# Expert output scatter reworked: unweighted selection, per-slot routing weight, split-precision matmuls and new PSUM banks

A Trainium2 kernel in raw Bass, reviewed for correctness before it was run.

## The reference

~~~python
import jax, jax.numpy as jnp
from jax import lax
import numpy as np
D_MODEL = 1024
BATCH = 1
SEQ = 256
DEPTH = 2
D_MIX = D_MODEL
MLA_HEADS = 8
NOPE_DIM = 64
ROPE_DIM = 32
V_DIM = 64
QK_DIM = NOPE_DIM + ROPE_DIM
Q_RANK = 256
KV_RANK = 128
MLA_WIDTH = MLA_HEADS * V_DIM
LRU_WIDTH = D_MIX - MLA_WIDTH
LRU_BLOCKS = 8
LRU_BLOCK = LRU_WIDTH // LRU_BLOCKS
CONV_WIDTH = 4
LRU_C = 8.0
IN_SPLITS = (Q_RANK, Q_RANK + KV_RANK, Q_RANK + KV_RANK + ROPE_DIM,
             Q_RANK + KV_RANK + ROPE_DIM + LRU_WIDTH)
IN_COLS = Q_RANK + KV_RANK + ROPE_DIM + 2 * LRU_WIDTH
D_FF = 2816
N_EXPERTS = 8
TOP_K = 2
D_FF_EXPERT = 3584
N_DENSE = (DEPTH + 1) // 2
N_MOE = DEPTH // 2
ROPE_THETA = 10000.0
Q_BLOCK = 128
EPS = 1e-6
kernel_name = "hymba_mla_rglru_moe_adaln_trunk"
def _rms(x, gain):
    xf = x.astype(jnp.float32)
    y = xf * lax.rsqrt(jnp.mean(xf * xf, axis=-1, keepdims=True) + EPS)
    return (y * gain.astype(jnp.float32)).astype(x.dtype)
def _rope(x, cos, sin):
    x1, x2 = jnp.split(x, 2, axis=-1)
    return jnp.concatenate([x1 * cos - x2 * sin, x1 * sin + x2 * cos], axis=-1)
def _modulate(c_act, w, b):
    m = (c_act @ w + b)[:, None, :]
    shift, scale, gate = jnp.split(m, 3, axis=-1)
    return shift, scale, gate
def _causal_attention(q, k, v, positions):
    B, S, H, _ = q.shape
    nb = S // Q_BLOCK
    qb = q.reshape(B, nb, Q_BLOCK, H, QK_DIM).transpose(1, 0, 2, 3, 4)
    pb = positions.reshape(B, nb, Q_BLOCK).transpose(1, 0, 2)
    scale = QK_DIM ** -0.5
    neg = jnp.finfo(jnp.float32).min
    def one_block(args):
        q_blk, p_blk = args
        s = jnp.einsum('bqhd,bkhd->bhqk', q_blk, k,
                       preferred_element_type=jnp.float32) * scale
        mask = positions[:, None, None, :] <= p_blk[:, None, :, None]
        p = jax.nn.softmax(jnp.where(mask, s, neg), axis=-1).astype(v.dtype)
        return jnp.einsum('bhqk,bkhd->bqhd', p, v)
    o = lax.map(one_block, (qb, pb))
    return o.transpose(1, 0, 2, 3, 4).reshape(B, S, H * V_DIM)
def _causal_conv(x, w, b):
    y = lax.conv_general_dilated(
        x, w[:, None, :].astype(x.dtype), window_strides=(1,),
        padding=[(CONV_WIDTH - 1, 0)], dimension_numbers=('NWC', 'WIO', 'NWC'),
        feature_group_count=x.shape[-1])
    return y + b
def _rglru(x, w_a, b_a, w_x, b_x, lam):
    B, S, _ = x.shape
    xb = x.reshape(B, S, LRU_BLOCKS, LRU_BLOCK)
    r = jax.nn.sigmoid((jnp.einsum('bsgi,gij->bsgj', xb, w_a).reshape(B, S, LRU_WIDTH) + b_a).astype(jnp.float32))
    i = jax.nn.sigmoid((jnp.einsum('bsgi,gij->bsgj', xb, w_x).reshape(B, S, LRU_WIDTH) + b_x).astype(jnp.float32))
    log_a = LRU_C * r * jax.nn.log_sigmoid(lam.astype(jnp.float32))
    a = jnp.exp(log_a)
    u = jnp.sqrt(-jnp.expm1(2.0 * log_a)) * (i * x.astype(jnp.float32))
    def combine(left, right):
        a1, b1 = left
        a2, b2 = right
        return a1 * a2, a2 * b1 + b2
    _, h = lax.associative_scan(combine, (a, u), axis=1)
    return h.astype(x.dtype)
def _hybrid_mixer(h, positions, cos, sin, w_in, latent_gain, w_q_up, w_kv_up, q_gain, k_gain,
                  conv_w, conv_b, w_a, b_a, w_x, b_x, lam, out_gain, w_out):
    B, S, _ = h.shape
    z = h @ w_in
    c_q, c_kv, k_r, x_rec, g_rec = jnp.split(z, IN_SPLITS, axis=-1)
    c_q = _rms(c_q, latent_gain[:Q_RANK])
    c_kv = _rms(c_kv, latent_gain[Q_RANK:])
    q = (c_q @ w_q_up).reshape(B, S, MLA_HEADS, QK_DIM)
    kv = (c_kv @ w_kv_up).reshape(B, S, MLA_HEADS, NOPE_DIM + V_DIM)
    k_nope, v = kv[..., :NOPE_DIM], kv[..., NOPE_DIM:]
    q_nope = _rms(q[..., :NOPE_DIM], q_gain[:NOPE_DIM])
    q_rope = _rope(_rms(q[..., NOPE_DIM:], q_gain[NOPE_DIM:]), cos[:, :, None, :], sin[:, :, None, :])
    k_nope = _rms(k_nope, k_gain[:NOPE_DIM])
    k_rope = _rope(_rms(k_r, k_gain[NOPE_DIM:]), cos, sin)
    qf = jnp.concatenate([q_nope, q_rope], axis=-1)
    kf = jnp.concatenate([k_nope, jnp.broadcast_to(k_rope[:, :, None, :], (B, S, MLA_HEADS, ROPE_DIM))], axis=-1)
    attn = _causal_attention(qf, kf, v, positions)
    xr = _causal_conv(x_rec, conv_w, conv_b)
    rec = _rglru(xr, w_a, b_a, w_x, b_x, lam) * jax.nn.gelu(g_rec)
    y = jnp.concatenate([_rms(attn, out_gain[:MLA_WIDTH]), _rms(rec, out_gain[MLA_WIDTH:])], axis=-1)
    return y @ w_out
def _swiglu(h, wg, wu, wd):
    return (jax.nn.silu(h @ wg) * (h @ wu)) @ wd
def _moe(h, w_router, wg, wu, wd):
    B, S, D = h.shape
    t = h.reshape(B * S, D)
    logits = (t @ w_router).astype(jnp.float32)
    top_val, top_idx = lax.top_k(logits, TOP_K)
    top_w = jax.nn.softmax(top_val, axis=-1)
    combine = jnp.sum(jax.nn.one_hot(top_idx, N_EXPERTS, dtype=jnp.float32) * top_w[..., None], axis=1)
    combine = combine.astype(t.dtype)
    out = jnp.zeros_like(t)
    for e in range(N_EXPERTS):
        out = out + combine[:, e:e + 1] * _swiglu(t, wg[e], wu[e], wd[e])
    return out.reshape(B, S, D)
def setup_inputs(seed: int = 0) -> dict:
    key = jax.random.key(seed)
    ks = jax.random.split(key, 32)
    f32 = jnp.float32
    def nrm(k, shape, fan_in):
        return jax.random.normal(k, shape, f32) * (fan_in ** -0.5)
    def gain(k, shape):
        return 1.0 + 0.02 * jax.random.normal(k, shape, f32)
    x = jax.random.normal(ks[0], (BATCH, SEQ, D_MODEL), f32)
    c = jax.random.normal(ks[1], (BATCH, D_MODEL), f32)
    offset = jax.random.randint(ks[2], (BATCH, 1), 0, 1024, dtype=jnp.int32)
    positions = offset + jnp.arange(SEQ, dtype=jnp.int32)[None, :]
    w_ada = jax.random.normal(ks[3], (DEPTH, 2, D_MODEL, 3 * D_MODEL), f32) * (0.1 * D_MODEL ** -0.5)
    gate_offset = jnp.concatenate([jnp.zeros((2 * D_MODEL,), f32), jnp.ones((D_MODEL,), f32)])
    b_ada = 0.02 * jax.random.normal(ks[4], (DEPTH, 2, 3 * D_MODEL), f32) + gate_offset
    norm_gain = gain(ks[5], (DEPTH, 2, D_MODEL))
    w_in = nrm(ks[6], (DEPTH, D_MODEL, IN_COLS), D_MODEL)
    latent_gain = gain(ks[7], (DEPTH, Q_RANK + KV_RANK))
    w_q_up = nrm(ks[8], (DEPTH, Q_RANK, MLA_HEADS * QK_DIM), Q_RANK)
    w_kv_up = nrm(ks[9], (DEPTH, KV_RANK, MLA_HEADS * (NOPE_DIM + V_DIM)), KV_RANK)
    q_gain = gain(ks[10], (DEPTH, QK_DIM))
    k_gain = gain(ks[11], (DEPTH, QK_DIM))
    conv_w = nrm(ks[12], (DEPTH, CONV_WIDTH, LRU_WIDTH), CONV_WIDTH)
    conv_b = 0.01 * jax.random.normal(ks[13], (DEPTH, LRU_WIDTH), f32)
    w_a = nrm(ks[14], (DEPTH, LRU_BLOCKS, LRU_BLOCK, LRU_BLOCK), LRU_BLOCK)
    b_a = 0.01 * jax.random.normal(ks[15], (DEPTH, LRU_WIDTH), f32)
    w_x = nrm(ks[16], (DEPTH, LRU_BLOCKS, LRU_BLOCK, LRU_BLOCK), LRU_BLOCK)
    b_x = 0.01 * jax.random.normal(ks[17], (DEPTH, LRU_WIDTH), f32)
    a8 = jax.random.uniform(ks[18], (DEPTH, LRU_WIDTH), f32, minval=0.9, maxval=0.999)
    a0 = a8 ** (1.0 / LRU_C)
    lru_lambda = jnp.log(a0) - jnp.log1p(-a0)
    out_gain = gain(ks[19], (DEPTH, D_MIX))
    w_out = nrm(ks[20], (DEPTH, D_MIX, D_MODEL), D_MIX)
    ffn_w_gate = nrm(ks[21], (N_DENSE, D_MODEL, D_FF), D_MODEL)
    ffn_w_up = nrm(ks[22], (N_DENSE, D_MODEL, D_FF), D_MODEL)
    ffn_w_down = nrm(ks[23], (N_DENSE, D_FF, D_MODEL), D_FF)
    router_w = nrm(ks[24], (N_MOE, D_MODEL, N_EXPERTS), D_MODEL)
    moe_w_gate = nrm(ks[25], (N_MOE, N_EXPERTS, D_MODEL, D_FF_EXPERT), D_MODEL)
    moe_w_up = nrm(ks[26], (N_MOE, N_EXPERTS, D_MODEL, D_FF_EXPERT), D_MODEL)
    moe_w_down = nrm(ks[27], (N_MOE, N_EXPERTS, D_FF_EXPERT, D_MODEL), D_FF_EXPERT)
    return {"x": x, "c": c, "positions": positions, "w_ada": w_ada, "b_ada": b_ada,
            "norm_gain": norm_gain, "w_in": w_in, "latent_gain": latent_gain, "w_q_up": w_q_up,
            "w_kv_up": w_kv_up, "q_gain": q_gain, "k_gain": k_gain, "conv_w": conv_w, "conv_b": conv_b,
            "w_a": w_a, "b_a": b_a, "w_x": w_x, "b_x": b_x, "lru_lambda": lru_lambda,
            "out_gain": out_gain, "w_out": w_out, "ffn_w_gate": ffn_w_gate, "ffn_w_up": ffn_w_up,
            "ffn_w_down": ffn_w_down, "router_w": router_w, "moe_w_gate": moe_w_gate,
            "moe_w_up": moe_w_up, "moe_w_down": moe_w_down}
def reference(x, c, positions, w_ada, b_ada, norm_gain, w_in, latent_gain, w_q_up, w_kv_up, q_gain,
              k_gain, conv_w, conv_b, w_a, b_a, w_x, b_x, lru_lambda, out_gain, w_out, ffn_w_gate,
              ffn_w_up, ffn_w_down, router_w, moe_w_gate, moe_w_up, moe_w_down):
    c_act = jax.nn.silu(c)
    inv_freq = ROPE_THETA ** (-jnp.arange(0, ROPE_DIM, 2, dtype=jnp.float32) / ROPE_DIM)
    ang = positions.astype(jnp.float32)[..., None] * inv_freq
    cos = jnp.cos(ang).astype(x.dtype)
    sin = jnp.sin(ang).astype(x.dtype)
    for l in range(DEPTH):
        shift, scale, gate = _modulate(c_act, w_ada[l, 0], b_ada[l, 0])
        h = _rms(x, norm_gain[l, 0]) * (1.0 + scale) + shift
        x = x + gate * _hybrid_mixer(h, positions, cos, sin, w_in[l], latent_gain[l], w_q_up[l],
                                     w_kv_up[l], q_gain[l], k_gain[l], conv_w[l], conv_b[l], w_a[l],
                                     b_a[l], w_x[l], b_x[l], lru_lambda[l], out_gain[l], w_out[l])
        shift, scale, gate = _modulate(c_act, w_ada[l, 1], b_ada[l, 1])
        h = _rms(x, norm_gain[l, 1]) * (1.0 + scale) + shift
        if l % 2 == 0:
            j = l // 2
            f = _swiglu(h, ffn_w_gate[j], ffn_w_up[j], ffn_w_down[j])
        else:
            j = l // 2
            f = _moe(h, router_w[j], moe_w_gate[j], moe_w_up[j], moe_w_down[j])
        x = x + gate * f
    return x
_drawn_inputs = setup_inputs
def setup_inputs(seed=0):
    import zlib
    import numpy as np
    out = dict(_drawn_inputs(seed))
    spreads = {}
    factors = {'k_gain': 2.852, 'b_a': 19.102, 'b_x': 6.325}
    for name, (base, spread) in spreads.items():
        noise = np.random.default_rng([zlib.crc32(name.encode()), seed]).standard_normal(out[name].shape)
        drawn = base * np.exp(spread * noise) if base else spread * noise
        out[name] = __import__('jax').numpy.asarray(drawn.astype(out[name].dtype))
    for name, factor in factors.items():
        out[name] = (out[name] * factor).astype(out[name].dtype)
    return out
~~~

## The kernel before

This version passed the check below.

Parts that the change does not touch are left out, as marked.

~~~python
from contextlib import ExitStack
import numpy as np
import concourse.bass as bass
from concourse import mybir
from concourse.alu_op_type import AluOpType as ALU
F32 = mybir.dt.float32
F32R = mybir.dt.float32r
I32 = mybir.dt.int32
U32 = mybir.dt.uint32
ACT = mybir.ActivationFunctionType
AX = mybir.AxisListType.X
P = 128
EPS = 1e-6
NEG = -1e30
GELU_A = 0.044715
GELU_B = float(np.sqrt(2.0 / np.pi))
FT = 2
EFT = 4
SLOTS = 7
SPLITS = 3
TWO_PI = 2.0 * np.pi
def cody_waite():
# ... lines 23 to 25 left out
def trunk(nc, x_in, c_in, pos_in, w_ada, b_ada, norm_gain, w_in, latent_gain, w_q_up, w_kv_up, q_gain, k_gain,
          conv_w, conv_b, w_a, b_a, w_x, b_x, lru_lambda, out_gain, w_out, ffn_gate, ffn_up, ffn_down,
          router_w, moe_gate, moe_up, moe_down, out):
    _, SEQ, D = x_in.shape
    DEPTH = w_ada.shape[0]
    IN_COLS = w_in.shape[2]
    Q_RANK = w_q_up.shape[1]
    KV_RANK = w_kv_up.shape[1]
    LRU = conv_w.shape[2]
    TAPS = conv_w.shape[1]
    QK = q_gain.shape[1]
    NOPE = 64
    ROPE = QK - NOPE
    HALF = ROPE // 2
    H = w_q_up.shape[2] // QK
    V = w_kv_up.shape[2] // H - NOPE
    RAW = Q_RANK + KV_RANK
    D_FF = ffn_gate.shape[2]
    NE = router_w.shape[2]
    D_FFE = moe_gate.shape[3]
    LAT = Q_RANK + KV_RANK + ROPE
    NT = SEQ // P
    KD = D // P
    LT = LRU // P
    FW = FT * P
    CHUNKS = D_FF // FW
    EW = EFT * P
    ECHUNKS = D_FFE // EW
    SCALE = float(QK) ** -0.5
# ... lines 55 to 57 left out
    with ExitStack() as ctx:
        def sb(name, cols, dt=F32):
            return ctx.enter_context(nc.sbuf_tensor(name, [P, cols], dt))
        def two_views(name, cols):
            with nc.sbuf_tensor(f"{name}_r", [P, cols], F32R) as rounded:
# ... lines 63 to 65 left out
        def sem(name):
            if name not in sems:
                sems[name] = ctx.enter_context(nc.semaphore(name))
            return sems[name]
        ps = ctx.enter_context(nc.psum_tensor("ps", [P, 8, 512], F32))
        PIECE = KD * EW
        HALFP = PIECE // 2
        arena = sb("arena", SLOTS * PIECE)
        CELL = 3 * D
        CELLS = SLOTS * PIECE // CELL
# ... lines 76 to 81 left out
        identr = ctx.enter_context(nc.sbuf_tensor("identr", [P, P], F32R))
# ... lines 83 to 132 left out
        PT = part(work, 5632, NT + 1, H, P)
# ... lines 134 to 152 left out
        f_tg = part(F, 0, FT * SEQ)
        f_hid = part(F, FT * SEQ, FT * SEQ)
        hh = part(tokensr, 0, KD, SEQ)
        hl = hTr
        fh = part(tokensr, KD * SEQ, 2, FT * SEQ)
        fl = part(Fr, 2 * FT * SEQ, 2, FT * SEQ)
        hTh = part(tokensr, 0, KD, P)
        hTl = part(tokensr, KD * P, KD, P)
        fTs = part(tokensr, 2 * KD * P, 2, EFT * P)
        hnat = part(F, 0, NT, D)
        e_tg = part(F, 2048, EW)
        e_hid = part(F, 2560, EW)
        fTs_last = part(Fr, 2048, 2, EFT * P)
        sel = part(F, 3072, NT, P)
        swT = part(F, 3328, NT * P)
        rowbuf = part(work, 12800, 512)
        cpad = part(work, 17728, KD, 63)
        pick = part(work, 18232, 8)
        gacc = lq.rearrange("p i n -> p (i n)")
        ynat = hT[:, 0:KD // 2, :].rearrange("p k n -> p (k n)")
        gate_cols = part(tokens, 0, KD, P)
        gate_row = hT[:, KD // 2:KD, :].rearrange("p k n -> p (k n)")
        pos_i = sb("pos_i", NT, I32)
        pos_f = sb("pos_f", NT)
        ivf = part(work, 2 * P, HALF)
        ang = part(work, 3 * P, 2, NT, HALF)
        angk = part(work, 4 * P, 2, NT, HALF)
        C0, NG, OG, LG, CW, CB, BA, BX, LM = 0, 8, 40, 56, 62, 94, 102, 110, 118
        SPLIT0, TOKENS = CELLS, CELLS + 2 * SPLITS * HALFP // CELL
        def place(cell, cols):
            if cell < CELLS:
                return arena[:, cell * CELL:cell * CELL + cols]
            if cell < TOKENS:
                return split[:, (cell - SPLIT0) * CELL:(cell - SPLIT0) * CELL + cols]
            return tokens[:, 0:cols]
        units = [("g", 0), ("u", 0)]
        for c in range(1, CHUNKS):
# ... lines 190 to 193 left out
        fills += [("win", 0, i, SPLIT0 + i, []) for i in range(4)]
        fills += [("gate", 0, i, None, [("ada_row", 6)] if i == 3 else []) for i in range(5)]
        fills += [("bias", 0, 0, None, [])]
        fills += [("small", 0, 0, None, [("wbd_zero", 1)])]
# ... lines 198 to 202 left out
        GATE = (((0, 1, 1, 2 * D), (1, 1, 2, 2 * D), (2, 1, TOKENS, 2 * D), (3, 3, 5, 0), (6, 2, 6, 0)),
                ((0, 3, 1, 0), (3, 3, 2, 0), (6, 2, 0, 0)))
        STEPS = [("gate", 0, k) for k in range(KD)] + [("ada", 1, k) for k in range(KD)]
        STEPS += [("gate", 1, k) for k in range(KD)] + [("ada", 2, k) for k in range(KD)]
        STEPS += [("ada", 3, k) for k in range(KD)]
        step = {name: n + 1 for n, name in enumerate(STEPS)}
        late = [("gate", 1, i, None, [("ada_step", step["ada", 1, KD - 1])] if i == 0 else [])
                for i in range(3)]
        late += [("ada", 2, k, (0, 1, 2, 1, 2, 1, 2, 1)[k],
# ... lines 212 to 241 left out
        NP = len(pieces)
        HP = 2 * NP
# ... lines 244 to 260 left out
        def wait_fill(eng, kind, a, i):
            cell, value = landed[kind, a, i]
            eng.wait_ge(late_sem(cell) if (kind, a) == ("ada", 2) else fill_sem(cell), value)
            return cell
        def ada_cols(a):
# ... lines 266 to 275 left out
        TABLE = 2 * NE + 1
        COUNT = 2 * TABLE
# ... lines 278 to 282 left out
        def piece_half(j):
            j = j % HP
            at = piece_slot(j // 2) * PIECE + (j % 2) * HALFP
            return arena[:, at:at + HALFP]
        def bank2(b, n=2):
            return ps[:, b:b + n, :].rearrange("p b n -> p (b n)")
        up_done = {c: 2 * pieces.index(("u", c)) + 1 for c in range(ECHUNKS)}
        turn_after = {up_done[c] + (2 if c < ECHUNKS - 1 else 1): c for c in range(ECHUNKS)}
        GATHER_AFTER = up_done[ECHUNKS - 1]
        SWT_AFTER = SPLIT_H_AFTER = GATHER_AFTER + 2
# ... lines 293 to 297 left out
        def _(sp):
# ... lines 299 to 362 left out
            AHEAD = (SPLITS + 1) // 2
# ... lines 364 to 373 left out
        def _(pool):
            g = nc.gpsimd
            g.memset(ident[:, :], 0.0).then_inc(sem("g0"), 1)
            g.memset(ones[:, :], 1.0).then_inc(sem("g0"), 1)
            g.memset(zero[:, :], 0.0).then_inc(sem("g0"), 1)
# ... lines 379 to 393 left out
            for l in range(DEPTH):
# ... lines 395 to 405 left out
                pool.wait_ge(sem("pad"), l + 1)
                g.memset(mark[:, 0:1], 0.0).then_inc(sem("wbd_zero"), 1)
                if l == 0:
                    for kind, a, k, cell, waits in late:
# ... lines 410 to 417 left out
            pool.wait_ge(sem("hnat_ps"), 1)
            g.memset(swT, 0.0).then_inc(sem("no_outputs"), 1)
            g.memset(ynat, 0.0).then_inc(sem("no_outputs"), 1)
            pool.wait_ge(sem("no_outputs"), 2)
            g.memset(mark[:, 3:4], 0.0).then_inc(sem("y_sb"), 1)
        @block.tensor
        def _(pe):
            mm = nc.tensor.matmul
            tr = nc.tensor.transpose
            def ada_rows(k):
# ... lines 428 to 431 left out
                last.then_inc(sem("ada_row"), 1)
            def row_columns(rows, bank):
                for i in range(4):
                    last = mm(ps[:, bank, 8 * i:8 * i + 8], rows[:, i * P:(i + 1) * P], pick, start=True, stop=True)
# ... lines 436 to 668 left out
            def experts():
                def behind_first_tile():
                    for i in range(SPLITS):
                        mm(ps[:, 0, 0:1], ident[:, :], zero[:, 0:1], start=True, stop=True).then_inc(sem("w_used"), 1)
                    ada_reduce(place(TOKENS, 3 * D), 3 * KD, 1, step["ada", 3, KD - 1])
                norm_transposes(3, behind_first_tile)
# ... lines 675 to 682 left out
                for t in range(NT):
                    for j in range(KD):
                        last = tr(ps[:, 2 * t + j // 4, (j % 4) * P:(j % 4 + 1) * P], hT[:, j, t * P:(t + 1) * P],
                                  ident[:, :])
                last.then_inc(sem("hnat_ps"), 1)
                pe.wait_ge(sem("chosen"), 1)
                mm(ps[:, 5, 0:NE], tri, rs[:, 0:NE], start=True, stop=True)
                mm(ps[:, 5, NE:2 * NE], ones[:, :], rs[:, 0:NE], start=True, stop=False)
                mm(ps[:, 5, NE:2 * NE], tri, rs[:, NE:2 * NE], start=False, stop=True)
                mm(ps[:, 5, 2 * NE:3 * NE], ones[:, :], rs[:, 0:NE], start=True, stop=False)
                mm(ps[:, 5, 2 * NE:3 * NE], ones[:, :], rs[:, NE:2 * NE], start=False, stop=True)\
                    .then_inc(sem("rank_ps"), 1)
                pe.wait_ge(sem("gate_cols"), 1)
                for j in range(KD):
                    last = mm(ps[:, 6 + j // 4, (j % 4) * P:(j % 4 + 1) * P], gate_cols[:, j, :], ident[:, :],
                              start=True, stop=True)
                last.then_inc(sem("gate_ps"), 1)
                pe.wait_ge(sem("hnat"), 2)
                pe.wait_ge(sem("meta"), 1)
                pe.wait_ge(sem("gate_row"), 1)
                gather(0)
                weights(0)
                passes = pe.value_load(meta[0:1, COUNT:COUNT + 1], min_val=NE, max_val=2 * NE)
                with pe.Fori(0, passes) as p:
                    one_pass(p)
                last_spread(passes)
            def gather(p):
                pe.wait_ge(sem("sel"), 2 * p + 1)
                for k in range(KD):
                    for t in range(NT):
                        last = mm(ps[:, 2 + k // 4, (k % 4) * P:(k % 4 + 1) * P], hnat[:, t, k * P:(k + 1) * P],
                                  sel[:, t, :], start=(t == 0), stop=(t == NT - 1))
                    if k % 4 == 3:
                        last.then_inc(sem("gath_ps"), 1)
            def weights(p):
                pe.wait_ge(sem("sel"), 2 * p + 2)
                for t in range(NT):
                    last = tr(ps[:, 7, t * P:(t + 1) * P], sel[:, t, :], ident[:, :])
                last.then_inc(sem("swT_ps"), 1)
            def spread(p, t):
                pe.wait_ge(sem("y_sb"), p + 1)
                if t == 0:
                    pe.wait_ge(sem("hT_lo"), 2 * p + 2)
                pe.wait_ge(sem("x_add"), 2 * p + t + 1)
                for half in range(2):
                    last = mm(ps[:, 2 + half, :], swT[:, t * P:(t + 1) * P], ynat[:, half * 512:(half + 1) * 512],
                              start=True, stop=True)
                last.then_inc(sem("spread_ps"), 1)
            def last_spread(p):
                pe.wait_ge(sem("y_sb"), p + 1)
                pe.wait_ge(sem("hT_lo"), 2 * p + 2)
                pe.wait_ge(sem("x_add"), 2 * p + 1)
                for t in range(NT):
                    for half in range(2):
                        mm(ps[:, 2 - 2 * t + half, :], swT[:, t * P:(t + 1) * P],
                           ynat[:, half * 512:(half + 1) * 512], start=True, stop=True)\
                            .then_inc(sem("last_ps"), 1)
            def one_pass(p):
                def triple(out_, xh, xl, at, n, first, last_):
                    b, c0 = at
                    h, lo = wh[:, b, c0:c0 + n], wl[:, b, c0:c0 + n]
                    mm(out_, xh, h, start=first, stop=False, skip_group_check=True)
                    mm(out_, xh, lo, start=False, stop=False, skip_group_check=True)
                    return mm(out_, xl, h, start=False, stop=last_, skip_group_check=True)
                for j in range(HP):
                    kind, c = pieces[j // 2]
                    half = j % 2
                    if kind == "g" and c == 0:
                        pe.wait_ge(sem("hT_lo"), 2 * p + half + 1)
                    if kind == "g" and c == 1 and half == 0:
                        pe.wait_ge(sem("x_add"), 2 * p + 3)
                    if kind == "d" and half == 0:
                        pe.wait_ge(sem("fT_lo"), p * ECHUNKS + c + 1)
                    pe.wait_ge(sem("w_lo"), p * HP + j + 1)
                    if kind == "d":
                        for f in range(EFT // 2):
                            ff = half * EFT // 2 + f
                            for n in range(2):
                                last = triple(ps[:, 4 + n, :], *(x_[:, ff * P:(ff + 1) * P] for x_ in fT_parts(c)),
                                              (j % SPLITS, f * D + n * 512), 512, c == 0 and ff == 0,
                                              c == ECHUNKS - 1 and ff == EFT - 1)
                    else:
                        for k in range(KD // 2):
                            kk = half * KD // 2 + k
                            last = triple(ps[:, 2 * (c % 2) + (kind == "u"), :], hTh[:, kk, :], hTl[:, kk, :],
                                          (j % SPLITS, k * EW), EW, kk == 0, kk == KD - 1)
                    last.then_inc(sem("w_used"), 1)
                    if j in (0, 2):
                        spread(p, j // 2)
                    if j == GATHER_AFTER:
                        gather(p + 1)
                    if j in turn_after:
                        c = turn_after[j]
                        pe.wait_ge(sem("e_hid"), p * ECHUNKS + c + 1)
                        if c == 1:
                            pe.wait_ge(sem("swT"), p + 1)
                        for f in range(EFT):
                            last = tr(ps[:, 6 + c % 2, f * P:(f + 1) * P], e_hid[:, f * P:(f + 1) * P], ident[:, :])
                        last.then_inc(sem("fT_ps"), 1)
                    if j == SWT_AFTER:
                        weights(p + 1)
            pe.wait_ge(sem("consts"), 1)
            pe.wait_ge(sem("rowsA_in"), 16 * 12)
            tr(ps[:, 0, 0:126], rowsA[0:126, :], ident[0:126, 0:126])
            tr(ps[0:QK, 0, 224:228], rowsC[0:4, :], ident[0:4, 0:4])
            tr(ps[:, 0, P:P + 96], rowsB[0:96, :], ident[0:96, 0:96]).then_inc(sem("cols_ps"), 1)
            pe.wait_ge(sem("cols_in"), 1)
            for l in range(DEPTH):
                mixer(l)
                if l == 0:
                    dense()
                else:
                    experts()
        @block.scalar
        def _(act):
            A = nc.scalar.activation
# ... lines 799 to 817 left out
            act.wait_ge(sem("cols_in"), 1)
            A(cact[:, :], colA[:, C0:C0 + KD], ACT.Tanh, scale=0.5).then_inc(sem("a_set"), 1)
            A(m2ls[:, :], colA[:, LM:LM + 8], ACT.Abs).then_inc(sem("a_set"), 1)
            act.wait_ge(sem("a_set"), 2)
# ... lines 822 to 824 left out
            act.wait_ge(sem("consts"), 3)
            A(identr[:, :], ident[:, :], ACT.Copy).then_inc(sem("a_set"), 1)
            A(maskr, mask, ACT.Copy).then_inc(sem("a_set"), 1)
            roots = [0]
            def root(n, at=0):
                roots[0] += 1
                act.wait_ge(sem("ms"), roots[0])
                A(rs[:, at:at + n], st[:, at:at + n], ACT.Sqrt).then_inc(sem("root"), 1)
            def norm(n, meanwhile=None):
                if n == 0:
# ... lines 835 to 840 left out
                if n == 0:
                    act.wait_ge(sem("ada_row"), KD)
                    A(rowbuf, ps[:, 7, :], ACT.Copy).then_inc(sem("row_sb"), 1)
                if meanwhile:
                    meanwhile()
# ... lines 846 to 858 left out
            def mixer(l):
# ... lines 860 to 868 left out
                act.wait_ge(sem("rec_ps"), 2 * l + 1)
                A(xp[:, :, TAPS - 1:], bank2(6).rearrange("p (i n) -> p i n", i=LT), ACT.Copy).then_inc(sem("xp"), 1)
                act.wait_ge(sem("xp"), l + 1)
                for i in range(LT):
# ... lines 873 to 875 left out
                act.wait_ge(sem("rec_ps"), 2 * l + 2)
                A(gr, bank2(0).rearrange("p (i n) -> p i n", i=LT), ACT.Copy).then_inc(sem("rec_sb"), 1)
                act.wait_ge(sem("rec_sb"), l + 1)
                A(lq, gr, ACT.Square).then_inc(sem("g_sq"), 1)
                def squares(t):
# ... lines 881 to 890 left out
                    A(v_sb[:, t, :].rearrange("p (h n) -> p h n", h=H), kv[:, :, NOPE:NOPE + V], ACT.Copy,
                      scale=rs[:, 33 + 3 * t:34 + 3 * t]).then_inc(sem("v"), 1)
                def turned_q(t, bq):
                    act.wait_ge(sem("qkT_ps"), 4 * l + 2 * t + 1)
                    A(qT[0:QK, :, t * P:(t + 1) * P], ps[0:QK, bq:bq + 2, :].rearrange("p b (h n) -> p (b h) n", h=4),
                      ACT.Copy, scale=gainc[0:QK, 4 + l:5 + l]).then_inc(sem("qT"), 1)
                squares(0)
                root(24)
# ... lines 899 to 933 left out
                act.wait_ge(sem("pT_ps"), 3 * l + 1)
                A(PT[:, 0, :, :].rearrange("p h n -> p (h n)"), bank2(4), ACT.Copy).then_inc(sem("pT_a"), 1)
                exps(1, s1, 6, SEQ, 0, list(range(0, 4)))
                exps(2, s1, 0, SEQ, 0, list(range(4, 8)))
                act.wait_ge(sem("pT_ps"), 3 * l + 3)
                A(PT[:, 1, 4:8, :].rearrange("p h n -> p (h n)"), ps[:, 6, :], ACT.Copy).then_inc(sem("pT_a"), 1)
                act.wait_ge(sem("lq_free"), l + 1)
                act.wait_ge(sem("lt"), 2 * l + 2)
# ... lines 942 to 958 left out
            def dense():
                def high(n):
                    kind, c = units[n]
                    act.wait_ge(sem(f"ffn_{kind}{c % 3}_in"), 16 * (c // 3 + 1))
                    if n >= SPLITS:
                        act.wait_ge(sem("f_wused"), n - SPLITS + 1)
                    A(wh[:, n % SPLITS, :], unit(kind, c), ACT.Copy).then_inc(sem("f_hi"), 1)
                norm(1, lambda: high(0))
                for half, ready in enumerate(("hT_act", "hT_dve")):
                    act.wait_ge(sem(ready), 2)
                    A(hh[:, 4 * half:4 * half + 4, :], hT[:, 4 * half:4 * half + 4, :], ACT.Copy)\
                        .then_inc(sem("hh"), 1)
                high(1)
                high(2)
                for n, (kind, c) in enumerate(units):
                    if kind == "u":
                        act.wait_ge(sem("f_wused"), n + 1)
                        A(f_tg, ps[:, 2 * (c % 2), :], ACT.Tanh, scale=0.5).then_inc(sem("f_tanh"), 1)
                        act.wait_ge(sem("f_hid"), c + 1)
                        A(fh[:, c % 2, :], f_hid, ACT.Copy).then_inc(sem("fh"), 1)
                    if n + SPLITS < len(units):
                        high(n + SPLITS)
                act.wait_ge(sem("f_wused"), len(units))
                gate_evac(1)
            def experts():
                norm(3, lambda: [high(0, j) for j in range(SPLITS)])
                act.wait_ge(sem("hnat_ps"), 1)
                A(hnat[:, 0, :], bank2(0), ACT.Copy).then_inc(sem("hnat"), 1)
                act.wait_ge(sem("w_dif"), 1)
                A(st[:, 8:10], st[:, 8:10], ACT.Exp).then_inc(sem("w_exp"), 1)
                act.wait_ge(sem("gate_ps"), 1)
                A(gate_row, bank2(6), ACT.Copy).then_inc(sem("gate_row"), 1)
                act.wait_ge(sem("meta"), 1)
                passes = act.value_load(meta[0:1, COUNT:COUNT + 1], min_val=NE, max_val=2 * NE)
                high_h(0)
                with act.Fori(0, passes) as p:
                    one_pass(p)
            def high(p, j):
                i = j // 2
                n = NP // SLOTS * p + i // SLOTS + 1
                act.wait_ge(sem(f"piece{piece_slot(i)}_in"), 16 * n)
                act.wait_ge(sem("w_used"), p * HP + j + 1)
                A(wh[:, j % SPLITS, :], piece_half(j), ACT.Copy).then_inc(sem("w_hi"), 1)
            def high_h(p):
                for half in range(2):
                    act.wait_ge(sem("gath_ps"), 2 * p + half + 1)
                    A(hTh[:, half * 4:half * 4 + 4, :].rearrange("p k n -> p (k n)"), ps[:, 2 + half, :], ACT.Copy)\
                        .then_inc(sem("hT_hi"), 1)
            def one_pass(p):
                for j in range(HP):
                    if j == 3:
                        act.wait_ge(sem("spread_ps"), 2 * p + 2)
                        act.wait_ge(sem("swT_ps"), p + 1)
                        A(swT, ps[:, 7, 0:NT * P], ACT.Copy).then_inc(sem("swT"), 1)
                    if j in silu_after:
                        c = silu_after[j]
                        act.wait_ge(sem("w_used"), p * HP + j + 1 + SPLITS)
                        A(e_tg, ps[:, 2 * (c % 2), :], ACT.Tanh, scale=0.5).then_inc(sem("e_tanh"), 1)
                    if j in turn_after:
                        act.wait_ge(sem("fT_ps"), p * ECHUNKS + turn_after[j] + 1)
                        A(fT_parts(turn_after[j])[0], ps[:, 6 + turn_after[j] % 2, :], ACT.Copy)\
                            .then_inc(sem("fT_hi"), 1)
                    if j == SPLIT_H_AFTER:
                        high_h(p + 1)
                    high(p, j + SPLITS)
            for l in range(DEPTH):
                mixer(l)
                if l == 0:
                    dense()
                else:
                    experts()
        @block.vector
        def _(dve):
# ... lines 1032 to 1038 left out
            def steps(kind, a, ks):
                for k in ks:
                    n = step[kind, a, k]
                    if kind == "ada":
                        w = place(wait_fill(dve, "ada", a, k), ada_cols(a))
                        acc = place(landed["ada", a, 0][0], ada_cols(a))
                    else:
                        if a == 0:
                            dve.wait_ge(sem("gate_in"), 16 * len(GATE[0]))
                        else:
                            dve.wait_ge(sem("late_gate_in"), 16 * len(GATE[1]))
                        k0, _, cell, at = [g for g in GATE[a] if g[0] <= k][-1]
# ... lines 1051 to 1065 left out
            def normalise(n, t):
                dve.wait_ge(sem("ss_n"), 2 * n + t + 1)
                rstd(1, 1.0 / D, t)
                if n == 0:
                    dve.wait_ge(sem("x_in"), 16)
                v.tensor_scalar(xn[:, t, :], x[:, t, :], rs[:, t:t + 1], None, ALU.mult).then_inc(sem("xn"), 1)
            dve.wait_ge(sem("cols_ps"), 1)
            dve.wait_ge(sem("g0"), 5)
# ... lines 1074 to 1081 left out
            link(v.tensor_tensor(cact[:, :], cact[:, :], colA[:, C0:C0 + KD], ALU.mult))
            v.tensor_copy(mark[:, 4:5], cact[:, 0:1]).then_inc(sem("setup"), 1)
            dve.wait_ge(sem("g0"), 5)
            v.tensor_copy(cpad[:, :, 31], cact[:, :]).then_inc(sem("cpad"), 1)
            dve.wait_ge(sem("consts"), 1)
            v.tensor_reduce(pick, ident.rearrange("p (g r) -> p r g", g=4)[:, 0:8, :], AX, ALU.add)\
                .then_inc(sem("cpad"), 1)
            for i in range(4):
# ... lines 1090 to 1103 left out
                if i == 1:
# ... lines 1105 to 1108 left out
                    for j in range(2):
# ... lines 1110 to 1121 left out
                        link(v.tensor_scalar(ang[:, j, :, :], ang[:, j, :, :], -3.1415925, 3.1415925, ALU.max, ALU.min))
                    v.tensor_copy(mark[:, 5:6], cact[:, 0:1]).then_inc(sem("ang"), 1)
                if i == 2:
                    dve.wait_ge(sem("a_set"), 4)
                    v.tensor_copy(mark[:, 6:7], cact[:, 0:1]).then_inc(sem("setup"), 1)
                if i == 3:
                    normalise(0, 0)
# ... lines 1129 to 1146 left out
            def gate_broadcast(a, bank):
                dve.wait_ge(sem("grow_ps"), a // 2 + 1)
                dve.wait_ge(sem("bias_in"), 16 * (a // 2 + 1))
                v.tensor_tensor(gate_home(a), bank2(bank), gate_home(a), ALU.add).then_inc(sem("gate_ok"), 1)
            def norm(n, meanwhile=None):
                if n == 2:
# ... lines 1153 to 1165 left out
            def residual(n):
# ... lines 1167 to 1170 left out
                dve.wait_ge(sem("yg_a"), 1)
                v.tensor_copy(mark[:, 7:8], cact[:, 0:1]).then_inc(sem("yg"), 1)
                dve.wait_ge(sem("res_ps"), 1)
                for t in range(NT):
                    v.tensor_tensor(x[:, t, :], x[:, t, :], bank2(2 * t), ALU.add).then_inc(sem("x_new"), 1)
                dve.wait_ge(sem("x_new"), 2 * n + 2)
            def bc(col, n):
# ... lines 1178 to 1193 left out
            def mixer(l):
# ... lines 1195 to 1216 left out
                dve.wait_ge(sem("root"), roots[0])
                v.reciprocal(rs[:, 32:38], rs[:, 40:46]).then_inc(sem("rl"), 1)
                dve.wait_ge(sem("rl"), l + 1)
                for t in range(NT):
# ... lines 1221 to 1353 left out
            def dense():
                def low(n):
                    dve.wait_ge(sem("f_hi"), n + 1)
                    v.tensor_tensor(wl[:, n % SPLITS, :], unit(*units[n]), wh[:, n % SPLITS, :].bitcast(F32),
                                    ALU.subtract).then_inc(sem("f_lo"), 1)
                norm(1, lambda: low(0))
                dve.wait_ge(sem("hT_dve"), 2)
# ... lines 1361 to 1389 left out
            def experts():
# ... lines 1391 to 1399 left out
                for t in range(NT):
# ... lines 1401 to 1412 left out
                    link(last)
                v.tensor_copy(mark[:, 10:11], cact[:, 0:1]).then_inc(sem("chosen"), 1)
                v.tensor_copy(mark[:, 11:12], cact[:, 0:1]).then_inc(sem("w_dif"), 1)
                dve.wait_ge(sem("hnat_ps"), 1)
                v.tensor_copy(hnat[:, 1, :], bank2(2)).then_inc(sem("hnat"), 1)
                dve.wait_ge(sem("w_exp"), 1)
                link(v.tensor_scalar(st[:, 10:12], st[:, 8:10], 1.0, None, ALU.add))
                link(v.reciprocal(st[:, 10:12], st[:, 10:12]))
                link(v.tensor_tensor(st[:, 8:10], st[:, 8:10], st[:, 10:12], ALU.mult))
                for t in range(NT):
                    one = part(F, 2584 + 64 * t, 2, 8)
                    link(v.tensor_scalar(one[:, 1, :], one[:, 1, :], st[:, 8 + t:9 + t], None, ALU.mult))
                    link(v.scalar_tensor_tensor(out=wts[:, t, :], in0=one[:, 0, :], scalar=st[:, 10 + t:11 + t],
                                                in1=one[:, 1, :], op0=ALU.mult, op1=ALU.add))
                dve.wait_ge(sem("rank_ps"), 1)
                pm = posm.rearrange("p t e -> p (t e)")
                link(v.scalar_tensor_tensor(out=pm, in0=ps[:, 5, 0:NT * NE], scalar=1.0, in1=rs[:, 0:NT * NE],
                                            op0=ALU.add, op1=ALU.mult))
                link(v.tensor_scalar(pm, pm, -1.0, None, ALU.add))
# ... lines 1432 to 1439 left out
                link(v.tensor_copy(meta[:, COUNT:], inc[:, NE - 1:NE]))
                link(v.tensor_tensor(inc, inc, per, ALU.subtract))
                started = part(F, 2732, TABLE, NE)
                starts = part(F, 2872, TABLE, NE)
                pass_of = iota[:, 0:TABLE].unsqueeze(2).broadcast_to([P, TABLE, NE])
                link(v.tensor_tensor(started, inc.unsqueeze(1).broadcast_to([P, TABLE, NE]), pass_of, ALU.is_le))
                link(v.tensor_tensor(starts, started, inc.unsqueeze(1).broadcast_to([P, TABLE, NE]), ALU.mult))
                expert_of = part(F, 3012, TABLE)
                first_of = part(F, 3032, TABLE)
                link(v.tensor_reduce(expert_of, started, AX, ALU.add))
                link(v.tensor_reduce(first_of, starts, AX, ALU.max))
                link(v.tensor_scalar(expert_of, expert_of, -1.0, None, ALU.add))
                link(v.tensor_tensor(first_of, iota[:, 0:TABLE], first_of, ALU.subtract))
                link(v.tensor_scalar(first_of, first_of, 1.0, None, ALU.min))
                link(v.tensor_copy(meta[:, 0:TABLE], expert_of))
                link(v.tensor_copy(meta[:, TABLE:COUNT], first_of))
                v.tensor_copy(mark[:, 14:15], cact[:, 0:1]).then_inc(sem("meta"), 1)
                v.tensor_copy(mark[:, 2:3], cact[:, 0:1]).then_inc(sem("x_add"), 1)
                select(0)
                low_h(0)
                passes = dve.value_load(meta[0:1, COUNT:COUNT + 1], min_val=NE, max_val=2 * NE)
                with dve.Fori(0, passes) as p:
                    one_pass(p)
                for t in range(NT):
                    for half in range(2):
                        dve.wait_ge(sem("last_ps"), 2 * t + half + 1)
                        cols = slice(512 * half, 512 * half + 512)
                        v.tensor_tensor(x[:, t, cols], x[:, t, cols], ps[:, 2 - 2 * t + half, :], ALU.add)\
                            .then_inc(sem("x_final"), 1)
            def low(p, j):
                dve.wait_ge(sem("w_hi"), p * HP + j + 1)
                v.tensor_tensor(wl[:, j % SPLITS, :], piece_half(j), wh[:, j % SPLITS, :].bitcast(F32),
                                ALU.subtract).then_inc(sem("w_lo"), 1)
            def low_h(p):
                for half in range(2):
                    dve.wait_ge(sem("hT_hi"), 2 * p + half + 1)
                    v.tensor_tensor(hTl[:, half * 4:half * 4 + 4, :].rearrange("p k n -> p (k n)"),
                                    ps[:, 2 + half, :],
                                    hTh[:, half * 4:half * 4 + 4, :].rearrange("p k n -> p (k n)").bitcast(F32),
                                    ALU.subtract).then_inc(sem("hT_lo"), 1)
            def select(p, weigh=(False, True)):
                e = dve.value_load(meta[0:1, bass.ds(p, 1)], min_val=0, max_val=NE - 1)
                second = dve.value_load(meta[0:1, bass.ds(p + TABLE, 1)], min_val=0, max_val=1)
                slots = iota[:, bass.ds(second * P, P)]
                for weighted in weigh:
                    if weighted:
                        dve.wait_ge(sem("gath_ps"), 2 * p + 2)
                    for t in range(NT):
                        place_ = posm[:, t, bass.ds(e, 1)]
                        last = v.tensor_scalar(sel[:, t, :], slots, place_, wts[:, t, bass.ds(e, 1)] if weighted
                                               else None, ALU.is_equal, *((ALU.mult,) if weighted else ()))
                    last.then_inc(sem("sel"), 1)
            def add(p, t):
                dve.wait_ge(sem("spread_ps"), 2 * p + t + 1)
                v.tensor_tensor(x[:, t, :], x[:, t, :], bank2(2), ALU.add).then_inc(sem("x_add"), 1)
            def one_pass(p):
                for j in range(HP):
                    if j in (0, 2):
                        add(p, j // 2)
                    if j == 10:
                        dve.wait_ge(sem("swT_ps"), p + 1)
                        select(p + 1, (False,))
                    if j in silu_after:
                        c = silu_after[j]
                        dve.wait_ge(sem("e_tanh"), p * ECHUNKS + c + 1)
                        b = 2 * (c % 2)
                        v.scalar_tensor_tensor(out=e_tg, in0=e_tg, scalar=1.0, in1=ps[:, b, :], op0=ALU.add,
                                               op1=ALU.mult).then_inc(sem("e_mid"), 1)
                        dve.wait_ge(sem("e_mid"), p * ECHUNKS + c + 1)
                        v.scalar_tensor_tensor(out=e_hid, in0=e_tg, scalar=0.5, in1=ps[:, b + 1, :], op0=ALU.mult,
                                               op1=ALU.mult).then_inc(sem("e_hid"), 1)
                    if j in turn_after:
                        c = turn_after[j]
                        dve.wait_ge(sem("fT_hi"), p * ECHUNKS + c + 1)
                        high, low_ = fT_parts(c)
                        v.tensor_tensor(low_, ps[:, 6 + c % 2, :], high.bitcast(F32), ALU.subtract)\
                            .then_inc(sem("fT_lo"), 1)
                    if j == GATHER_AFTER + 1:
                        select(p + 1, (True,))
                    if j == SPLIT_H_AFTER:
                        low_h(p + 1)
                    if j == HP - 1:
                        dve.wait_ge(sem("w_used"), (p + 1) * HP + SPLITS)
                        v.tensor_tensor(ynat, bank2(4), gate_row, ALU.mult).then_inc(sem("y_sb"), 1)
                    low(p, j + SPLITS)
            for l in range(DEPTH):
                mixer(l)
                if l == 0:
                    dense()
                else:
                    experts()
_INS = ["x", "c", "positions", "w_ada", "b_ada", "norm_gain", "w_in", "latent_gain", "w_q_up", "w_kv_up", "q_gain",
        "k_gain", "conv_w", "conv_b", "w_a", "b_a", "w_x", "b_x", "lru_lambda", "out_gain", "w_out", "ffn_w_gate",
        "ffn_w_up", "ffn_w_down", "router_w", "moe_w_gate", "moe_w_up", "moe_w_down"]
def kernel(**inputs):
    import concourse.bacc as bacc
    from concourse.bass_utils import run_bass_kernel_spmd
    nc = bacc.Bacc("TRN2", target_bir_lowering=False, num_devices=1)
    arrays, args = {}, []
    for name in _INS:
        a = np.ascontiguousarray(inputs[name])
        arrays[f"in_{name}"] = a
        args.append(nc.dram_tensor(f"in_{name}", a.shape, mybir.dt.from_np(a.dtype), kind="ExternalInput").ap())
    shape = arrays["in_x"].shape
    args.append(nc.dram_tensor("out_x", shape, F32, kind="ExternalOutput").ap())
# ... lines 1545 to 1548 left out
~~~

## The change

Each expert pass scatters the previous pass's outputs back to token rows. The change builds one unweighted 0/1 selection per pass and obtains each slot's routing weight with a tiny matmul. That weight is folded into the evacuation that produces `ynat`. The scatter can then run as float32r matmuls on a high/low split of `ynat`, with both token tiles issued together into banks 2 to 5, so the tensor engine spends less time on it and waits less often.

~~~diff
--- before.py
+++ after.py
@@ -164,8 +164,13 @@
         e_hid = part(F, 2560, EW)
         fTs_last = part(Fr, 2048, 2, EFT * P)
         sel = part(F, 3072, NT, P)
         swT = part(F, 3328, NT * P)
+        swTr = part(Fr, 3328, NT * P)
+        yh = part(tokensr, 2 * KD * P, D)
+        yl = part(Fr, 2048, D)
+        w_tok = rs[:, 32:34]
+        w_slot = rs[:, 34:35]
         rowbuf = part(work, 12800, 512)
         cpad = part(work, 17728, KD, 63)
         pick = part(work, 18232, 8)
         gacc = lq.rearrange("p i n -> p (i n)")
@@ -706,33 +711,35 @@
                 with pe.Fori(0, passes) as p:
                     one_pass(p)
                 last_spread(passes)
             def gather(p):
-                pe.wait_ge(sem("sel"), 2 * p + 1)
+                pe.wait_ge(sem("sel"), p + 1)
                 for k in range(KD):
                     for t in range(NT):
                         last = mm(ps[:, 2 + k // 4, (k % 4) * P:(k % 4 + 1) * P], hnat[:, t, k * P:(k + 1) * P],
                                   sel[:, t, :], start=(t == 0), stop=(t == NT - 1))
                     if k % 4 == 3:
                         last.then_inc(sem("gath_ps"), 1)
             def weights(p):
-                pe.wait_ge(sem("sel"), 2 * p + 2)
-                for t in range(NT):
-                    last = tr(ps[:, 7, t * P:(t + 1) * P], sel[:, t, :], ident[:, :])
+                for t in range(NT):
+                    tr(ps[:, 7, t * P:(t + 1) * P], sel[:, t, :], ident[:, :])
+                for t in range(NT):
+                    last = mm(ps[:, 7, NT * P:NT * P + 1], sel[:, t, :], w_tok[:, t:t + 1], start=(t == 0),
+                              stop=(t == NT - 1))
                 last.then_inc(sem("swT_ps"), 1)
-            def spread(p, t):
-                pe.wait_ge(sem("y_sb"), p + 1)
-                if t == 0:
-                    pe.wait_ge(sem("hT_lo"), 2 * p + 2)
-                pe.wait_ge(sem("x_add"), 2 * p + t + 1)
-                for half in range(2):
-                    last = mm(ps[:, 2 + half, :], swT[:, t * P:(t + 1) * P], ynat[:, half * 512:(half + 1) * 512],
-                              start=True, stop=True)
-                last.then_inc(sem("spread_ps"), 1)
+            def spread(p):
+                pe.wait_ge(sem("yl"), p + 1)
+                pe.wait_ge(sem("hT_lo"), 2 * p + 2)
+                for t in range(NT):
+                    rows = swTr[:, t * P:(t + 1) * P]
+                    for half in range(2):
+                        cols = slice(half * 512, (half + 1) * 512)
+                        mm(ps[:, 2 + 2 * t + half, :], rows, yh[:, cols], start=True, stop=False)
+                        last = mm(ps[:, 2 + 2 * t + half, :], rows, yl[:, cols], start=False, stop=True)
+                    last.then_inc(sem("spread_ps"), 1)
             def last_spread(p):
                 pe.wait_ge(sem("y_sb"), p + 1)
                 pe.wait_ge(sem("hT_lo"), 2 * p + 2)
-                pe.wait_ge(sem("x_add"), 2 * p + 1)
                 for t in range(NT):
                     for half in range(2):
                         mm(ps[:, 2 - 2 * t + half, :], swT[:, t * P:(t + 1) * P],
                            ynat[:, half * 512:(half + 1) * 512], start=True, stop=True)\
@@ -749,10 +756,12 @@
                     half = j % 2
                     if kind == "g" and c == 0:
                         pe.wait_ge(sem("hT_lo"), 2 * p + half + 1)
                     if kind == "g" and c == 1 and half == 0:
-                        pe.wait_ge(sem("x_add"), 2 * p + 3)
+                        pe.wait_ge(sem("x_add"), 2 * p + 1)
                     if kind == "d" and half == 0:
+                        if c == 0:
+                            pe.wait_ge(sem("x_add"), 2 * p + 2)
                         pe.wait_ge(sem("fT_lo"), p * ECHUNKS + c + 1)
                     pe.wait_ge(sem("w_lo"), p * HP + j + 1)
                     if kind == "d":
                         for f in range(EFT // 2):
@@ -766,10 +775,10 @@
                             kk = half * KD // 2 + k
                             last = triple(ps[:, 2 * (c % 2) + (kind == "u"), :], hTh[:, kk, :], hTl[:, kk, :],
                                           (j % SPLITS, k * EW), EW, kk == 0, kk == KD - 1)
                     last.then_inc(sem("w_used"), 1)
-                    if j in (0, 2):
-                        spread(p, j // 2)
+                    if j == 2:
+                        spread(p)
                     if j == GATHER_AFTER:
                         gather(p + 1)
                     if j in turn_after:
                         c = turn_after[j]
@@ -1005,12 +1014,16 @@
                     A(hTh[:, half * 4:half * 4 + 4, :].rearrange("p k n -> p (k n)"), ps[:, 2 + half, :], ACT.Copy)\
                         .then_inc(sem("hT_hi"), 1)
             def one_pass(p):
                 for j in range(HP):
+                    if j == 0:
+                        act.wait_ge(sem("y_sb"), p + 1)
+                        A(yh, ynat, ACT.Copy).then_inc(sem("yh"), 1)
                     if j == 3:
                         act.wait_ge(sem("spread_ps"), 2 * p + 2)
                         act.wait_ge(sem("swT_ps"), p + 1)
-                        A(swT, ps[:, 7, 0:NT * P], ACT.Copy).then_inc(sem("swT"), 1)
+                        A(swTr, ps[:, 7, 0:NT * P], ACT.Copy)
+                        A(w_slot, ps[:, 7, NT * P:NT * P + 1], ACT.Copy).then_inc(sem("swT"), 1)
                     if j in silu_after:
                         c = silu_after[j]
                         act.wait_ge(sem("w_used"), p * HP + j + 1 + SPLITS)
                         A(e_tg, ps[:, 2 * (c % 2), :], ACT.Tanh, scale=0.5).then_inc(sem("e_tanh"), 1)
@@ -1453,9 +1466,8 @@
                 link(v.tensor_scalar(first_of, first_of, 1.0, None, ALU.min))
                 link(v.tensor_copy(meta[:, 0:TABLE], expert_of))
                 link(v.tensor_copy(meta[:, TABLE:COUNT], first_of))
                 v.tensor_copy(mark[:, 14:15], cact[:, 0:1]).then_inc(sem("meta"), 1)
-                v.tensor_copy(mark[:, 2:3], cact[:, 0:1]).then_inc(sem("x_add"), 1)
                 select(0)
                 low_h(0)
                 passes = dve.value_load(meta[0:1, COUNT:COUNT + 1], min_val=NE, max_val=2 * NE)
                 with dve.Fori(0, passes) as p:
@@ -1476,30 +1488,28 @@
                     v.tensor_tensor(hTl[:, half * 4:half * 4 + 4, :].rearrange("p k n -> p (k n)"),
                                     ps[:, 2 + half, :],
                                     hTh[:, half * 4:half * 4 + 4, :].rearrange("p k n -> p (k n)").bitcast(F32),
                                     ALU.subtract).then_inc(sem("hT_lo"), 1)
-            def select(p, weigh=(False, True)):
+            def select(p):
                 e = dve.value_load(meta[0:1, bass.ds(p, 1)], min_val=0, max_val=NE - 1)
                 second = dve.value_load(meta[0:1, bass.ds(p + TABLE, 1)], min_val=0, max_val=1)
                 slots = iota[:, bass.ds(second * P, P)]
-                for weighted in weigh:
-                    if weighted:
-                        dve.wait_ge(sem("gath_ps"), 2 * p + 2)
-                    for t in range(NT):
-                        place_ = posm[:, t, bass.ds(e, 1)]
-                        last = v.tensor_scalar(sel[:, t, :], slots, place_, wts[:, t, bass.ds(e, 1)] if weighted
-                                               else None, ALU.is_equal, *((ALU.mult,) if weighted else ()))
-                    last.then_inc(sem("sel"), 1)
+                for t in range(NT):
+                    v.tensor_scalar(sel[:, t, :], slots, posm[:, t, bass.ds(e, 1)], None, ALU.is_equal)
+                v.tensor_copy(w_tok.unsqueeze(2), wts[:, :, bass.ds(e, 1)]).then_inc(sem("sel"), 1)
             def add(p, t):
                 dve.wait_ge(sem("spread_ps"), 2 * p + t + 1)
-                v.tensor_tensor(x[:, t, :], x[:, t, :], bank2(2), ALU.add).then_inc(sem("x_add"), 1)
+                v.tensor_tensor(x[:, t, :], x[:, t, :], bank2(2 + 2 * t), ALU.add).then_inc(sem("x_add"), 1)
             def one_pass(p):
                 for j in range(HP):
-                    if j in (0, 2):
-                        add(p, j // 2)
+                    if j == 0:
+                        dve.wait_ge(sem("yh"), p + 1)
+                        v.tensor_tensor(yl, ynat, yh.bitcast(F32), ALU.subtract).then_inc(sem("yl"), 1)
+                    if j in (3, 4):
+                        add(p, j - 3)
                     if j == 10:
                         dve.wait_ge(sem("swT_ps"), p + 1)
-                        select(p + 1, (False,))
+                        select(p + 1)
                     if j in silu_after:
                         c = silu_after[j]
                         dve.wait_ge(sem("e_tanh"), p * ECHUNKS + c + 1)
                         b = 2 * (c % 2)
@@ -1513,15 +1523,15 @@
                         dve.wait_ge(sem("fT_hi"), p * ECHUNKS + c + 1)
                         high, low_ = fT_parts(c)
                         v.tensor_tensor(low_, ps[:, 6 + c % 2, :], high.bitcast(F32), ALU.subtract)\
                             .then_inc(sem("fT_lo"), 1)
-                    if j == GATHER_AFTER + 1:
-                        select(p + 1, (True,))
                     if j == SPLIT_H_AFTER:
                         low_h(p + 1)
                     if j == HP - 1:
                         dve.wait_ge(sem("w_used"), (p + 1) * HP + SPLITS)
-                        v.tensor_tensor(ynat, bank2(4), gate_row, ALU.mult).then_inc(sem("y_sb"), 1)
+                        dve.wait_ge(sem("swT"), p + 1)
+                        v.scalar_tensor_tensor(out=ynat, in0=bank2(4), scalar=w_slot, in1=gate_row, op0=ALU.mult,
+                                               op1=ALU.mult).then_inc(sem("y_sb"), 1)
                     low(p, j + SPLITS)
             for l in range(DEPTH):
                 mixer(l)
                 if l == 0:
~~~

## The check

The check is the build for the chip, then a run in the instruction-level simulator with its race detector on. The run must end, and the outputs must be finite and agree with the reference within bounds. The ways it can end:

A. it passes
B. a data race: two accesses to the same memory (SBUF, PSUM or DRAM) that nothing orders, a PSUM bank conflict among them
C. a semaphore race: a wait that different increments can meet, or an increment or clear that is not ordered with a wait and can change what the wait sees
D. deadlock or hang: instructions wait on each other for ever, whether the build finds the cycle, the simulator stops, or the run times out
E. NaN or inf turns up in an output or on the way
F. wrong values: finite, but they differ from the reference by more than the check allows
G. a read of memory that was never written or still holds another tile's data, or an access out of bounds
H. the build refuses the kernel: no space, an operand or instruction that the hardware rules do not allow, or a check of the builder such as low-precision accumulation
I. the chip stops the program with an error

## The review, before the run

Forms hidden in the cut lines are inferred: pieces run g0 u0 g1 u1 d0 g2 …, so HP = 42, `up_done` = 3, 7, 13 … 37, and turns fall at 5, 9 … 33, 38.

**Overlays (highest risk).** `yh` covers `fTs` (tokens 2048–3071). `yl` covers `e_tg`, `e_hid` and `fTs_last` (F 2048–3071).
- ACT writes `yh` after `y_sb` ≥ p+1. DVE raises that only after `w_used` ≥ (p+1)*HP+SPLITS of the previous pass, so d5 and d6 have finished reading.
- PE reads both in `spread`, between pieces 2 and 3. ACT writes `e_tg` only after `spread_ps` ≥ 2p+2 and piece 3. `e_hid` follows `e_tanh`, and `fTs` is rewritten after `fT_ps`. All are ordered.
- Pass 0: ACT has already waited for `gath_ps` in `high_h(0)`, which follows PE's reads of the tokens cell. The DVE temporaries up to 3049 are consumed by linked copies before `yl`.

**swT/swTr.**
- Pool zeroes the bytes before `y_sb` 1. PE reaches them through y_sb → yh → yl, so pass 0 reads zeros, not unwritten memory.
- ACT overwrites after `spread_ps` 2p+2.
- The increment of `swT` sits on the second ACT copy, and in-order completion covers the first. PE waits for `swT` ≥ p+1 at turn c = 1, before the next spread and before bank 7 is reused.
- `last_spread` reads the same bytes as float32; values are 0 or 1, so rounding loses nothing.

**w_tok, w_slot, sel.**
- `select(p + 1)` waits for `swT_ps` ≥ p+1, so `gather(p)` and `weights(p)` have finished reading `sel` and `w_tok`.
- `sel` rises once per select, matching `gather`'s p+1. `weights` follows `gather` in PE order, so its dropped wait is covered.
- DVE waits for `swT` before reading `w_slot`. ACT's next write follows the next `y_sb`.
- Pass p's `w_slot` scales pass p's output, and pass p's `swTr` scatters it in pass p+1. The indices match.
- Shapes: `w_tok.unsqueeze(2)` and `wts[:, :, ds(e,1)]` are both [P,2,1].

**PSUM.**
- Spread uses banks 2,3 for t=0 and 4,5 for t=1. Banks 2,3 are freed by `hT_lo` ≥ 2p+2. Banks 4,5 are freed by DVE's `ynat` read, before `yl`. Rank data in bank 5 is consumed before pass 0.
- g1 (j=4) waits for `x_add` ≥ 2p+1 and d0 (j=8) for 2p+2. With the seed increment removed, the two adds give exactly 2p+1 and 2p+2.
- Bank 1's open u0 accumulation is untouched.
- In bank 7 the weight column is 256, beside the transposes. The Trainium skill's PSUM page says `first_mm` clears bits over the bank but not data, so the transposed values survive, and t=1 accumulates on column 256.

**x ordering at the end.** `last_spread` drops its `x_add` wait, but PE already waited for 2p+2 at d0 of the last pass. `last_ps` carries that order to DVE's final adds. Banks 2,3 there are covered by `hT_lo`.

**Deadlock.** At the seam DVE raises `y_sb` at j=41, then does `low` for piece 2 of the next pass. ACT splits `yh`, DVE makes `yl`, and PE spreads after piece 2. Piece 3's low part comes after `yl` and does not depend on the spread. DVE's j=3 add waits only for PE work after piece 2, and piece 4 waits for that add. There is no cycle.

**Build and numerics.** Both spread operands are F32R. `yh` plus rounded `yl` keeps nearly full precision against an exact 0/1 matrix. The routing weight goes through a plain fp32 matmul with one moving column, a form already used with `zero[:, 0:1]`.

**Least trust.** `rs[:, 32:35]` must be free during the passes, since the definitions of `posm` and `wts` are cut. The names `yh` and `yl` must be new as variables and semaphores. Next is the float32r read of swT bytes first written through the float32 view, should a build rule follow addresses.

Chances: A 86, B 4, C 1, D 2, E 0.5, F 3, G 1, H 2, I 0.5.
Forecast: A.

## The result

The version read memory that it had not written, or went out of bounds.

~~~text
RuntimeError: Attempt to read data for sbuf tensor F_r (id: 10) accessed memory that's potentially conflicting with
  - F (line 60, 
~~~

## The repair

A later version passed the same check. Against the failing version:

~~~diff
--- before.py
+++ after.py
@@ -158,20 +158,20 @@
         fl = part(Fr, 2 * FT * SEQ, 2, FT * SEQ)
         hTh = part(tokensr, 0, KD, P)
         hTl = part(tokensr, KD * P, KD, P)
         fTs = part(tokensr, 2 * KD * P, 2, EFT * P)
         hnat = part(F, 0, NT, D)
         e_tg = part(F, 2048, EW)
         e_hid = part(F, 2560, EW)
         fTs_last = part(Fr, 2048, 2, EFT * P)
         sel = part(F, 3072, NT, P)
-        swT = part(F, 3328, NT * P)
         swTr = part(Fr, 3328, NT * P)
+        swT = swTr.bitcast(F32)
         yh = part(tokensr, 2 * KD * P, D)
         yl = part(Fr, 2048, D)
         w_tok = rs[:, 32:34]
         w_slot = rs[:, 34:35]
         rowbuf = part(work, 12800, 512)
         cpad = part(work, 17728, KD, 63)
         pick = part(work, 18232, 8)
         gacc = lq.rearrange("p i n -> p (i n)")
         ynat = hT[:, 0:KD // 2, :].rearrange("p k n -> p (k n)")
~~~

## Why

The fault is that one stretch of SBUF is written through one tensor and read through another. `F` and `F_r` are two tensors over the same bytes. `two_views` opens `nc.sbuf_tensor(f"{name}_r", [P, cols], F32R)`, and the tool reports the read from `F_r` as conflicting with `F`. With the change the transposed selection has two names there, the old `swT` and the new `swTr`:

- `swT = part(F, 3328, NT * P)`
- `swTr = part(Fr, 3328, NT * P)`

The offset and the length are the same, but the owning tensors differ.

The order of events for pass 0 is as follows.

1. Pool runs `g.memset(swT, 0.0)`, a write recorded under `F`. It then raises `y_sb`.
2. ACT waits for `y_sb` and writes `yh`. DVE waits for `yh` and writes `yl`. PE waits for `yl`.
3. After piece j = 2, PE runs `spread(p)`, whose matmuls take `rows = swTr[:, t * P:(t + 1) * P]`. This is a read under `F_r`.
4. In the printed lines, the first write under `F_r` to those columns is `A(swTr, ps[:, 7, 0:NT * P], ACT.Copy)` at j = 3. It sits behind `act.wait_ge(sem("spread_ps"), 2 * p + 2)`, so it comes after the read in step 3.

At step 3 the bytes still belong to `F`, so the simulator refuses: "Attempt to read data for sbuf tensor F_r (id: 10) accessed memory that's potentially conflicting with" `F`. The semaphores order the write and the read correctly, and the bytes hold zeros. What is missing is a write through the tensor that is read.

The old version had no such read. Its `spread` read `swT`, and both the memset and ACT's copy wrote `swT`, all through `F`. The change moved the in-loop writer and reader to `swTr` and left the memset on `swT`.

The tail has the mirror image. `last_spread` reads `swT` through `F` after ACT's copies wrote `swTr` through `F_r`. The run stopped before reaching it, so whether the checker would refuse that read too was not run.

The repair deletes the `part(F, …)` definition and writes `swT = swTr.bitcast(F32)`. That line does the work. `swT` is now a float32 reading of the same `F_r` region, so the memset, ACT's copy, `spread` and `last_spread` all go through one tensor. The line for `swTr` is unchanged and now stands first only because `swT` is built from it.

Addresses, values and semaphores stay as they were. The repair therefore corrects the ownership record rather than a wrong datum. It is the proper form all the same, since it leaves the checker on and gives these accesses one owner.

The message is cut short and names no instruction. That the refused read is the first `spread` follows from the code. The other `F_r` operand there, `yl`, is written in full through `F_r` by DVE before PE reads it, and the repair touches nothing but `swT`.

## On a chip

Probably only the checker objects: by the code the memset is ordered before the matmul and both names cover the same bytes, so the array would read the zeros that Pool wrote, and later the 0 or 1 entries of the selection. This rests on the code alone; no chip run is shown.

## The review in hindsight

The review missed the fault at "PE reaches them through y_sb → yh → yl, so pass 0 reads zeros, not unwritten memory." The ordering there is right. It assumed that ordered bytes at the right address are enough, without checking which tensor the write and the read each go through.

The same assumption stands behind "`last_spread` reads the same bytes as float32; values are 0 or 1, so rounding loses nothing", which settles the values and leaves ownership unasked.

The review came close under least trust, naming "the float32r read of swT bytes first written through the float32 view". It took that for a possible build rule, put 1 on G, and forecast A.

The code offered the warning. Elsewhere in the printed lines, where the kernel reads rounded data as float32, it uses a bitcast of the same tensor: `wh[:, j % SPLITS, :].bitcast(F32)`, `high.bitcast(F32)`, and in the change itself `yh.bitcast(F32)`. The pair `swT`/`swTr` is the exception, with `part(F, …)` beside `part(Fr, …)` at one offset and accesses that cross between them. Listing writer and reader by tensor for pass 0 would have shown Pool writing `F` and PE reading `F_r`.

## What to carry to other kernels

When two SBUF tensors are laid over the same bytes, list each write and the reads it serves by tensor as well as by address. The simulator here refused a read through one tensor of bytes last written through the other, though semaphores ordered the two and the bytes were valid. When a buffer's dtype change puts it in another tensor, move every access to that tensor, through a bitcast where a memset or a read keeps the old dtype, above all the initial memset before the loop and the reads after it. To read live float32r data as float32, take a bitcast of the one tensor, and check that the bytes are right in both dtypes, since a bitcast converts nothing.
